# A change to a kernel

A Trainium2 kernel in Tile. Each change is traced through the code before it is run; then its result is given, and at the end why.

## The inputs

From the reference program:

~~~python
D_MODEL = 1024
BATCH = 1
SEQ = 4096
DEPTH = 1
D_MIX = D_MODEL
NORM_EPS = 1e-6
GLA_HEADS = 4
GLA_DK = 64
GLA_DV = 128
GLA_KW = GLA_HEADS * GLA_DK
GLA_VW = GLA_HEADS * GLA_DV
GLA_GATE_RANK = 16
GLA_TAU = 16.0
GLA_CHUNK = 64
RWKV_HEAD = 64
RWKV_W = D_MIX - GLA_VW
RWKV_HEADS = RWKV_W // RWKV_HEAD
RWKV_DECAY_RANK = 64
RWKV_A_RANK = 64
RWKV_GN_EPS = 64e-5
GLA_SPLITS = (GLA_KW, GLA_KW, GLA_VW, GLA_GATE_RANK, GLA_VW)
RWKV_SHIFT_SPLITS = (RWKV_W, RWKV_W, RWKV_W, RWKV_DECAY_RANK, RWKV_A_RANK)
GLA_IN = sum(GLA_SPLITS)
RWKV_SHIFT_W = sum(RWKV_SHIFT_SPLITS)
RWKV_IN = RWKV_SHIFT_W + RWKV_W
IN_WIDTH = GLA_IN + RWKV_IN
kernel_name = "hymba_gla_rwkv7_hybrid"
_drawn_inputs = setup_inputs
def setup_inputs(seed: int = 0) -> dict:
    key = jax.random.key(seed)
    ks = jax.random.split(key, 20)
    n = jax.random.normal
    L = DEPTH
    return {
        "x": n(ks[0], (BATCH, SEQ, D_MODEL), jnp.float32),
        "norm_w": 1.0 + 0.05 * n(ks[1], (L, D_MODEL), jnp.float32),
        "w_in": n(ks[2], (L, D_MODEL, IN_WIDTH), jnp.float32) * D_MODEL ** -0.5,
        "gla_gate_up": n(ks[3], (L, GLA_GATE_RANK, GLA_KW), jnp.float32) * GLA_GATE_RANK ** -0.5,
        "gla_gate_bias": 0.1 * n(ks[4], (L, GLA_KW), jnp.float32),
        "gla_norm_w": 1.0 + 0.05 * n(ks[5], (L, GLA_DV), jnp.float32),
        "rwkv_mu": jax.random.uniform(ks[6], (L, RWKV_SHIFT_W), jnp.float32),
        "rwkv_w0": jax.random.uniform(ks[7], (L, RWKV_W), jnp.float32, -6.0, -1.0),
        "rwkv_w_up": 0.1 * n(ks[8], (L, RWKV_DECAY_RANK, RWKV_W), jnp.float32),
        "rwkv_a0": 0.1 * n(ks[9], (L, RWKV_W), jnp.float32),
        "rwkv_a_up": 0.1 * n(ks[10], (L, RWKV_A_RANK, RWKV_W), jnp.float32),
        "rwkv_k_k": 0.85 + 0.05 * n(ks[11], (L, RWKV_W), jnp.float32),
        "rwkv_k_a": 1.0 + 0.05 * n(ks[12], (L, RWKV_W), jnp.float32),
        "rwkv_r_k": 0.1 * n(ks[13], (L, RWKV_HEADS, RWKV_HEAD), jnp.float32),
        "rwkv_ln_w": 1.0 + 0.05 * n(ks[14], (L, RWKV_W), jnp.float32),
        "rwkv_ln_b": 0.02 * n(ks[15], (L, RWKV_W), jnp.float32),
        "w_out": n(ks[16], (L, D_MIX, D_MODEL), jnp.float32) * D_MIX ** -0.5,
        "final_norm_w": 1.0 + 0.05 * n(ks[17], (D_MODEL,), jnp.float32),
    }
def setup_inputs(seed=0):
    import zlib
    import numpy as np
    out = dict(_drawn_inputs(seed))
    spreads = {}
    factors = {'gla_gate_bias': 3.511,
     'gla_norm_w': 2.685,
     'rwkv_w_up': 4.182,
     'rwkv_a0': 4.006,
     'rwkv_k_k': 3.057,
     'rwkv_k_a': 2.926,
     'rwkv_ln_w': 3.357,
     'rwkv_ln_b': 7.878}
    for name, (base, spread) in spreads.items():
        noise = np.random.default_rng([zlib.crc32(name.encode()), seed]).standard_normal(out[name].shape)
        drawn = base * np.exp(spread * noise) if base else spread * noise
        out[name] = __import__('jax').numpy.asarray(drawn.astype(out[name].dtype))
    for name, factor in factors.items():
        out[name] = (out[name] * factor).astype(out[name].dtype)
    return out
~~~

## The kernel

This version passes the check below.

~~~python
import math
from contextlib import ExitStack
import concourse.bass as bass
import concourse.tile as tile
from concourse import bass_isa, mybir
from concourse.masks import make_identity
from concourse._compat import with_exitstack
F32 = mybir.dt.float32
F16 = mybir.dt.float16
I32 = mybir.dt.int32
U8 = mybir.dt.uint8
AF = mybir.ActivationFunctionType
ALU = mybir.AluOpType
AX = mybir.AxisListType
PSUM = bass.MemoryType.PSUM
DRAM = bass.MemoryType.DRAM
P = 128
DM = 1024
KT = 8
TB = 512
C = 64
NW = {"r": 4, "g": 3, "o": 2}
NSA = 1
NXR = 2
NEWTON = {"a": "a", "g": "a", "c": "c"}
NM = {"g": 5, "r": 5}
STEP = 4
LAG = 2.3
XL = 0.0
PB = {"inr": 1, "ing": 1, "ino": 1, "ch": 1, "y": 1, "ab": 2, "g": 1}
NC = TB // C
DECAY = math.exp(-0.5)
W_WA = 0
W_R, W_RK, W_RV, W_RG = 1, 5, 9, 13
W_Q, W_K, W_V, W_GG = 17, 19, 21, 25
NWT = 29
PK_MU = 0
PK_W0 = 13
PK_A0 = 17
PK_KK = 21
PK_KA = 25
PK_RK = 29
PK_LW = 33
PK_LB = 37
PK_GB = 41
PK_GN = 43
PK_NW = 44
PK_FN = 52
NPK = 60
CK_BONES = 0
CK_GONES = 32
CK_C64 = 64
CK_MC = 128
CK_MG = 256
CK_SM = 384
CK_GM = 896
NCK = 1408
@with_exitstack
def hymba_kernel(ctx, tc, xT, wt, wg, wo, wua, gup, pk, ck, out):
    nc = tc.nc
    nc.scalar.preload_act_table_set("exp_and_others")
    NT = out.shape[1]
    NB = NT // TB
    one = ctx.enter_context(tc.tile_pool(name="one", bufs=1))
    wp = ctx.enter_context(tc.tile_pool(name="wp", bufs=1))
    big = ctx.enter_context(tc.tile_pool(name="big", bufs=1))
    un = ctx.enter_context(tc.tile_pool(name="un", bufs=1))
    rt = ctx.enter_context(tc.tile_pool(name="rt", bufs=1))
    dr = ctx.enter_context(tc.tile_pool(name="dr", bufs=1, space=DRAM))
    psp = ctx.enter_context(tc.tile_pool(name="psp", bufs=1, space=PSUM))
    TABLES = ("pkt", "scl", "invs", "hinv", "mu_s", "omu_s", "carry", "wosc", "woinv", "gnh")
    now = [0.0]
    streams = []
    ready, used, busy = {}, {}, {}
    def parts(ap):
        if ap.tensor.name.rsplit("_", 1)[0] in TABLES:
            return []
        if ap.space == DRAM:
            return [(ap.tensor.name, 0)]
        a = ap.start_partition()
        return [(ap.tensor.name, h) for h in range(a // 64, (a + ap.shape[0] - 1) // 64 + 1)]
    def place(eng, t, d):
        q = busy.setdefault(eng, [])
        while q and q[0][1] < now[0] - 100:
            q.pop(0)
        i = 0
        for i, (a, e) in enumerate(q):
            if t + d <= a:
                break
            t = max(t, e)
        else:
            i = len(q)
        q.insert(i, (t, t + d))
        return t
    def account(eng, out, ins, d, lag):
        rdy = lambda k: (lambda r: r[0] - 0.1 if r[1] == eng and eng in "VSG" else r[0])(ready.get(k, (0.0, "")))
        t = max([0.0] + [rdy(k) for a in ins for k in parts(a)]
                + [used.get(k, 0.0) for k in parts(out)]
                + [rdy(k) for k in parts(out) if eng != "T"])
        if eng == "T":
            t = max(t, now[0])
            now[0] = t + d
        else:
            t = place(eng, t, d)
        for a in ins:
            for k in parts(a):
                used[k] = max(used.get(k, 0.0), t + d + 0.1)
        for k in parts(out):
            ready[k] = (t + d + lag, eng)
    RATE = {"V": (0.07, 1 / 960), "S": (0.2, 1 / 1400), "G": (0.07, 1.6 / 960)}
    class Engine:
        def __init__(self, name, eng):
            self.name, self.eng = name, eng
        def __getattr__(self, op):
            f = getattr(self.eng, op)
            def call(*a, **kw):
                aps = [x for x in list(a) + list(kw.values()) if isinstance(x, bass.AP)]
                if aps:
                    o, ins = aps[0], aps[1:]
                    n = max(math.prod(x.shape) // max(x.shape[0], 1) for x in aps)
                    if self.name == "T":
                        r = ins[-1] if op == "matmul" else ins[0]
                        n = math.prod(r.shape) // r.shape[0] if op == "matmul" else r.shape[0]
                        account("T", o, ins, n * (4 if r.dtype == F32 else 1) / 2400, 0.25)
                    elif self.name == "D":
                        b = math.prod(o.shape) * (2 if o.dtype == F16 else 4)
                        account("D", o, ins, max(0.06, b / 3.6e5), LAG)
                    else:
                        fix, per = RATE[self.name]
                        account(self.name, o, ins, fix + n * per, 0.2)
                return f(*a, **kw)
            return call
    def after(*what):
        t = 0.0
        for x in what:
            if isinstance(x, tuple):
                r = ring.get((x[0], F32))
                for i in range(x[1] if r else 0):
                    y = r[1][(r[0] + i) % len(r[1])]
                    t = max([t] + [used.get(k, 0.0) for k in parts(y)])
            else:
                t = max([t] + [ready.get(k, (0.0, ""))[0] for k in parts(x)])
        return t
    def spawn(gen, prio):
        streams.append([prio, 0.0, None, gen])
    def run():
        while streams:
            can = [s for s in streams if s[2] is None or s[2]()]
            go = [s for s in can if s[1] <= now[0]]
            if not go:
                now[0] = min(s[1] for s in can)
                continue
            s = min(go, key=lambda s: s[0])
            try:
                y = next(s[3])
            except StopIteration:
                streams.remove(s)
                continue
            s[1], s[2] = (now[0], y) if callable(y) else (y, None)
    V, S, G, T, D = (Engine(n, e) for n, e in (("V", nc.vector), ("S", nc.scalar), ("G", nc.gpsimd), ("T", nc.tensor), ("D", nc.sync)))
    ring = {}
    def sb(pool, shape, dt, tag, bufs=1):
        key = (tag, dt)
        if key not in ring:
            ring[key] = [0, [pool.tile(shape, dt, tag=f"{tag}_{i}", name=f"{tag}_{i}") for i in range(bufs)]]
        r = ring[key]
        t = r[1][r[0] % len(r[1])]
        r[0] += 1
        return t
    def tmp():
        return sb(rt, [P, TB], F32, "xr", NXR)
    f4 = lambda t: t.rearrange("p (c t) -> p c t", c=4)
    f3 = lambda t: t.rearrange("p (c t) -> p c t", c=NC)
    xp = [[sb(big, [P, 2, 2, TB], F16, f"x16_{i}_{k}") for k in range(KT // 2)] for i in range(2)]
    x16 = [[x[k // 2][:, k % 2] for k in range(KT)] for x in xp]
    mfree = {k: [sb(big, [P, TB], F32, f"mg{k}{i}") for i in range(n)] for k, n in NM.items()}
    xfirst = (mfree["g"] + mfree["r"])[:KT]
    wot = lambda: sb(wp, [P, 2, KT, P], F16, "wo", NW["o"])
    for k in range(KT):
        D.dma_start(xfirst[k], xT[P * k:P * k + P, 0:TB])
    pkt = sb(one, [P, NPK], F32, "pkt")
    D.dma_start(pkt, pk)
    mc = sb(one, [P, 4, P], U8, "mc")
    mg = sb(one, [P, 4, P], U8, "mg")
    bones = sb(one, [P, 32], F32, "bones")
    gones = sb(one, [P, 32], F32, "gones")
    c64 = sb(one, [P, 64], F32, "c64")
    smask = sb(one, [P, TB], U8, "smask")
    gmask = sb(one, [P, TB], U8, "gmask")
    D.dma_start(bones, ck[:, CK_BONES:CK_BONES + 32])
    D.dma_start(gones, ck[:, CK_GONES:CK_GONES + 32])
    D.dma_start(c64, ck[:, CK_C64:CK_C64 + 64])
    ident = sb(one, [P, P], F32, "ident")
    make_identity(nc, ident)
    wuat = sb(one, [P, 512], F32, "wuat")
    D.dma_start(wuat, wua)
    gupt = sb(one, [P, 256], F32, "gupt")
    G.memset(gupt, 0.0)
    for g in range(4):
        D.dma_start(gupt[32 * g:32 * g + 16, :], gup)
    half_p = sb(one, [P, 12], F32, "half_p")
    V.tensor_scalar_mul(half_p, pkt[:, PK_W0:PK_W0 + 12], 0.5)
    hka = sb(one, [P, 8], F32, "hka")
    V.tensor_scalar_mul(hka[:, 0:4], pkt[:, PK_KA:PK_KA + 4], 0.5)
    V.tensor_scalar(hka[:, 4:8], pkt[:, PK_KA:PK_KA + 4], -0.5, 1.0, ALU.mult, ALU.add)
    omu = sb(one, [P, 13], F32, "omu")
    V.tensor_scalar(omu, pkt[:, PK_MU:PK_MU + 13], -1.0, 1.0, ALU.mult, ALU.add)
    mu_s = sb(one, [P, 13], F32, "mu_s")
    omu_s = sb(one, [P, 13], F32, "omu_s")
    invs = sb(one, [P, 32], F32, "invs")
    hinv = sb(one, [P, 32], F32, "hinv")
    carry = sb(one, [P, 13], F32, "carry")
    V.memset(carry, 0.0)
    gnh = sb(one, [P, 4], F32, "gnh")
    Sst = [sb(one, [P, 64], F32, f"Sst{p}") for p in range(4)]
    Gst = [sb(one, [P, P], F32, f"Gst{j}") for j in range(2)]
    for t in Sst + Gst:
        G.memset(t, 0.0)
    NBUF = 2
    De = [sb(un, [P, NC, P], F32, f"De{i}") for i in range(NBUF)]
    Do = [sb(un, [P, NC, P], F32, f"Do{i}") for i in range(NBUF)]
    Nb = [sb(un, [P, NC, P], F32, f"Nb{i}") for i in range(NBUF)]
    TT = [sb(un, [P, NC, 64], F32, f"TT{i}") for i in range(NBUF)]
    SC = [sb(un, [P, 4, P], F32, f"SC{i}") for i in range(1)]
    for i in range(NBUF):
        G.memset(De[i], 0.0)
        V.memset(Do[i], 0.0)
        G.memset(Nb[i], 0.0)
        V.memset(TT[i], 0.0)
    G.memset(SC[0], 0.0)
    def pow2(mx, s_out, i_out):
        b = sb(rt, [P, 4], F32, "pw", 4)
        V.tensor_scalar_max(b[:, 0:1], mx, 1e-30)
        V.tensor_scalar(b[:, 1:2].bitcast(I32), b[:, 0:1].bitcast(I32), 0x7F800000, None, ALU.bitwise_and)
        V.tensor_scalar(s_out.bitcast(I32), b[:, 1:2].bitcast(I32), -1.0, float(268 << 23), ALU.mult, ALU.add)
        V.tensor_scalar(i_out.bitcast(I32), b[:, 1:2].bitcast(I32), float(-(14 << 23)), None, ALU.add)
    def absmax_scale(src, s_out, i_out):
        m = sb(rt, [P, 2], F32, "am", 4)
        V.tensor_reduce(m[:, 0:1], src, op=ALU.max, axis=AX.XY if len(src.shape) == 3 else AX.X, apply_absolute_value=True)
        G.partition_all_reduce(m[:, 1:2], m[:, 0:1], P, bass_isa.ReduceOp.absmax)
        pow2(m[:, 1:2], s_out, i_out)
    raws = [xp[1][i].rearrange("p k a t -> p (k a t)").bitcast(F32).rearrange("p (k t) -> p k t", k=KT) for i in range(4)]
    hls = [wot(), wot()]
    wdr = [dr.tile([2, P, KT, P], F16, tag=f"wdr{i}", name=f"wdr{i}") for i in range(NWT + KT)]
    wgs = sb(one, [P, 2, KT, 32], F16, "wgs")
    scl = sb(one, [P, 40], F32, "scl")
    wosc = sb(one, [P, KT], F32, "wosc")
    woinv = sb(one, [P, KT], F32, "woinv")
    nwx = sb(one, [P, 10], F32, "nwx")
    split_done = set()
    def split(src, sc, h, l):
        S.activation(h, src, AF.Copy, scale=sc)
        V.scalar_tensor_tensor(l, src, sc, h, ALU.mult, ALU.subtract)
    def get_w(i, st="g"):
        if i not in split_done:
            yield lambda: i in split_done
        if st == "o":
            if done["W"] < NWT + KT:
                yield lambda: done["W"] == NWT + KT
            w = wot()
            w = [w[:, 0], w[:, 1]]
        else:
            w = [sb(wp, [P, KT, P], F16, "w" + st, NW[st]) for _ in range(2)]
        for a in range(2):
            D.dma_start(w[a], wdr[i][a])
        return w
    def load_raw(n, i):
        D.dma_start(raws[n % 4], wt[i] if i < NWT else wo[i - NWT])
    def split_w(n, i):
        raw, hl = raws[n % 4], hls[n % 2]
        if i >= NWT:
            k = i - NWT
            absmax_scale(raw, wosc[:, k:k + 1], woinv[:, k:k + 1])
            split(raw, wosc[:, k:k + 1], hl[:, 0], hl[:, 1])
        else:
            iv = invs[:, i:i + 1]
            absmax_scale(raw, scl[:, i:i + 1], iv)
            split(raw, scl[:, i:i + 1], hl[:, 0], hl[:, 1])
            V.tensor_scalar(iv, iv, nwx[:, 9:10], 0.125 if W_Q <= i < W_K else 1.0, ALU.mult, ALU.mult)
            if W_R <= i < W_RG or i == W_WA:
                j = i - 1 if i else 12
                V.tensor_tensor(mu_s[:, j:j + 1], pkt[:, j:j + 1], iv, ALU.mult)
                V.tensor_tensor(omu_s[:, j:j + 1], omu[:, j:j + 1], iv, ALU.mult)
            elif i >= W_GG or W_RG <= i < W_Q:
                V.tensor_scalar_mul(hinv[:, i:i + 1], iv, 0.5)
                if i >= W_GG:
                    h = i - W_GG
                    V.tensor_tensor(gnh[:, h:h + 1], hinv[:, i:i + 1], pkt[:, PK_GN:PK_GN + 1], ALU.mult)
        D.dma_start(wdr[i].rearrange("a p k t -> p a (k t)"), hl.rearrange("p a k t -> p a (k t)"))
        split_done.add(i)
        done["W"] += 1
    def w_order():
        a = [W_WA] + [w + p for p in range(4) for w in (W_RK, W_R, W_RV, W_RG)]
        g = [x for j in range(2) for x in (W_K + j, W_Q + j, W_V + 2 * j, W_V + 2 * j + 1, W_GG + 2 * j, W_GG + 2 * j + 1)]
        o = []
        while a or g:
            o += a[:3] + g[:2]
            a, g = a[3:], g[2:]
        return o + [NWT + n for n in range(KT)]
    def newton(src, mul, add, mx, st):
        v = sb(rt, [P, P], F32, "nv" + NEWTON[st])
        y = sb(rt, [P, P], F32, "ny" + st)
        t = sb(rt, [P, P], F32, "nt" + NEWTON[st])
        if mx is not None:
            V.tensor_scalar_max(v, src, mx)
        else:
            V.tensor_scalar(v, src, mul, add, ALU.mult, ALU.add)
        V.tensor_scalar(t.bitcast(I32), v.bitcast(I32), 1, None, ALU.logical_shift_right)
        V.tensor_scalar(y.bitcast(I32), t.bitcast(I32), -1.0, float(0x5F1FFFF9), ALU.mult, ALU.add)
        for a, c in ((-0.703952253, 1.681913948), (-0.5, 1.5000003)):
            V.tensor_tensor(t, y, y, ALU.mult)
            V.scalar_tensor_tensor(t, t, a, v, ALU.mult, ALU.mult)
            V.scalar_tensor_tensor(y, t, c, y, ALU.add, ALU.mult)
        return y
    def stat_mm(ps, ones, src):
        for g in range(4):
            T.matmul(ps[32 * g:32 * g + 32, 0:P], lhsT=ones, rhs=src[:, P * g:P * g + P], start=True, stop=True)
    def bcast(rows, heads, o, st):
        d = sb(dr, [heads, 4, P], F32, "bcd" + st, 2)
        if heads == 2:
            D.dma_start(d.rearrange("h g t -> g h t"), rows[0:P:16])
        else:
            D.dma_start(d[0], rows[0:P:32])
        n = P // heads
        D.dma_start(o, d.rearrange("h g t -> h (g t)").unsqueeze(1).broadcast_to((heads, n, TB)))
    def pbank(tag):
        return sb(psp, [P, TB], F32, tag, PB[tag])
    def x_block(b):
        acc = sb(rt, [P, TB], F32, "xacc")
        for k in range(KT):
            xr = sb(rt, [P, TB], F32, "xr", NXR)
            if b > 0:
                D.dma_start(xr, xT[P * k:P * k + P, TB * b:TB * b + TB])
            x = xr if b > 0 else xfirst[k]
            if k == 0:
                S.activation(acc, x, AF.Square)
            else:
                S.activation(xr, x, AF.Square)
                (G if b > 0 else V).tensor_tensor(acc, acc, xr, ALU.add)
        yield after(acc, ("ino", 1))
        ps = pbank("ino")
        stat_mm(ps, gones, acc)
        y = newton(ps[:, 0:P], 1.0 / DM, 1e-6, None, "g")
        rb = sb(rt, [P, TB], F32, "xacc")
        bcast(y, 1, rb, "x")
        xs = x16[b % 2]
        for k in range(KT):
            if b > 0:
                t = sb(rt, [P, TB], F32, "xr", NXR)
                D.dma_start(t, xT[P * k:P * k + P, TB * b:TB * b + TB])
            else:
                t = xfirst[k]
            V.scalar_tensor_tensor(t, t, nwx[:, k:k + 1], rb, ALU.mult, ALU.mult)
            S.copy(xs[k][:, 0, :], t)
            V.tensor_tensor(xs[k][:, 1, :], t, xs[k][:, 0, :], ALU.subtract)
        done["X0"] += 1
        yield now[0]
    def proj(w, xs, st="g"):
        yield after(w[0], xs[STEP - 1], ("in" + st, 1))
        ps = pbank("in" + st)
        for n, (a, c) in enumerate(((0, 0), (0, 1), (1, 0))):
            for k in range(KT):
                if k % STEP == 0 and n + k > 0:
                    yield after(w[a], xs[k + STEP - 1])
                T.matmul(ps, lhsT=w[a][:, k, :], rhs=xs[k][:, c, :], start=(n == 0 and k == 0), stop=(n == 2 and k == KT - 1))
        return ps
    def shift(ps, j, o):
        a = sb(rt, [P, TB + 1], F32, "sa", NSA)
        S.copy(a[:, 0:1], carry[:, j:j + 1])
        S.activation(a[:, 1:TB + 1], ps, AF.Copy, scale=mu_s[:, j:j + 1])
        V.scalar_tensor_tensor(o, ps, omu_s[:, j:j + 1], a[:, 0:TB], ALU.mult, ALU.add)
        S.copy(carry[:, j:j + 1], a[:, TB:TB + 1])
        return o
    lo, hi = slice(0, 64), slice(64, 128)
    def rwkv_ab(u, p, b, xs, WA):
        de, do, nb, tt = De[u % NBUF], Do[u % NBUF], Nb[u % NBUF], TT[u % NBUF]
        cs_ = slice(P * p, P * p + P)
        tA = lambda tag, n=1: sb(rt, [P, TB], F32, tag, n)
        rk = shift((yield from proj((yield from get_w(W_RK + p, "r")), xs, "r")), 4 + p, tA("rk"))
        rn = tA("rn")
        S.activation(rn, rk, AF.Square, scale=pkt[:, PK_KK + p:PK_KK + p + 1])
        yield after(("ab", 1))
        pz = pbank("ab")
        T.matmul(pz, lhsT=wuat[0:64, cs_], rhs=WA[0:64, :], start=True, stop=True)
        E = tA("E")
        S.activation(E, pz, AF.Tanh, scale=0.5, bias=half_p[:, p:p + 1])
        G.tensor_scalar(E, E, 0.5, 0.5, ALU.mult, ALU.add)
        V.tensor_tensor_scan(E, smask, E, 0.0, ALU.mult, ALU.add)
        EP = sb(rt, [P, NC, C + 1], F32, "EP", 1)
        G.memset(EP[:, :, 0:1], 1.0)
        S.activation(EP[:, :, 1:C + 1], f3(E), AF.Exp, scale=-DECAY)
        S.activation(E, E, AF.Exp, scale=DECAY)
        EM = f3(E)
        PC = sb(rt, [P, NC, 1], F32, "PC", 3)
        V.tensor_copy(PC, EP[:, :, C:C + 1])
        yield after(("ab", 1))
        pa = pbank("ab")
        T.matmul(pa, lhsT=wuat[64:128, cs_], rhs=WA[64:128, :], start=True, stop=True)
        ta = tA("ta")
        S.activation(ta, pa, AF.Tanh, scale=0.5, bias=half_p[:, 4 + p:5 + p])
        kf = tA("kf")
        G.tensor_scalar(kf, ta, hka[:, p:p + 1], hka[:, 4 + p:5 + p], ALU.mult, ALU.add)
        V.tensor_tensor(kf, kf, rk, ALU.mult)
        yield after(rn, ("ab", 1))
        pst = pbank("ab")
        stat_mm(pst, bones, rn)
        bcast(newton(pst[:, 0:P], None, None, 1e-24, "a"), 2, rn, "a")
        V.scalar_tensor_tensor(rn, rk, pkt[:, PK_KK + p:PK_KK + p + 1], rn, ALU.mult, ALU.mult)
        V.scalar_tensor_tensor(ta, ta, 1.0, rn, ALU.add, ALU.mult)
        r = shift((yield from proj((yield from get_w(W_R + p, "r")), xs, "r")), p, tA("r"))
        bk = sb(un, [P, NC, P], F32, "bk", 2)
        yield lambda: done["C"] >= u - 1
        for q_, d_ in ((lo, de), (hi, do)):
            V.tensor_tensor(d_[q_, :, 64:128], f3(r)[q_], EP[q_, :, 1:C + 1], ALU.mult)
        for q_, ob, ok in ((lo, lo, hi), (hi, hi, lo)):
            V.tensor_tensor(bk[q_, :, ok], f3(kf)[q_], EM[q_], ALU.mult)
        V.scalar_tensor_tensor(r, r, pkt[:, PK_RK + p:PK_RK + p + 1], kf, ALU.mult, ALU.mult)
        for q_, d_ in ((lo, de), (hi, do)):
            V.tensor_tensor(d_[q_, :, 0:64], f3(rn)[q_], EP[q_, :, 0:C], ALU.mult)
        for q_, ob, ok in ((lo, lo, hi), (hi, hi, lo)):
            V.scalar_tensor_tensor(bk[q_, :, ob], f3(ta)[q_], -0.5, EM[q_], ALU.mult, ALU.mult)
        v = shift((yield from proj((yield from get_w(W_RV + p, "r")), xs, "r")), 8 + p, tA("v"))
        yield after(r, ("ab", 1))
        pst = pbank("ab")
        stat_mm(pst, bones, r)
        brow = sb(rt, [P, P], F32, "brow", 1)
        S.copy(brow, pst[:, 0:P])
        bv = tA("bv", 2)
        bcast(brow, 2, bv, "b")
        V.tensor_tensor(bv, bv, v, ALU.mult)
        yield after(bk, de, do, ("ab", 2))
        for c0 in range(0, NC, 4):
            pe = f4(pbank("ab"))
            po = f4(pbank("ab"))
            for i in range(4):
                T.matmul(pe[:, i, :], lhsT=bk[0:64, c0 + i, :], rhs=de[0:64, c0 + i, :], start=True, stop=True)
                T.matmul(po[:, i, :], lhsT=bk[64:128, c0 + i, :], rhs=do[64:128, c0 + i, :], start=True, stop=True)
            cc = slice(c0, c0 + 4)
            V.copy_predicated(nb[0:64, cc, :], mc[0:64], pe[0:64])
            V.copy_predicated(nb[64:128, cc, :], mc[64:128], po[64:128])
            V.copy_predicated(de[64:128, cc, :], mc[64:128], pe[64:128])
            V.copy_predicated(do[0:64, cc, :], mc[0:64], po[0:64])
            yield after(("ab", 2))
        F = sb(rt, [P, 1024], F32, "f4", 1).rearrange("p (k t) -> p k t", k=32)
        nd = sb(dr, [4, NC, 32, 32], F32, "nd", 2)
        for q in range(4):
            h = 32 * (q % 2)
            D.dma_start(nd[q].rearrange("c j i -> j c i"), nb[32 * q:32 * q + 32, :, h:h + 32])
        D.dma_start(F, nd.rearrange("q c j i -> (q c) (j i)").unsqueeze(0).broadcast_to((4, 32, 1024)))
        Tc = sb(rt, [P, 8, 32], F32, "Tc", 1)
        tm = sb(rt, [P, 8, 32], F32, "tm", 1)
        G.memset(Tc, 0.0)
        for g in range(4):
            G.memset(Tc[32 * g:32 * g + 32].rearrange("p m i -> p (m i)")[:, g:256:36], 1.0)
        for j in range(31):
            m, w = j // 4 + 1, 31 - j
            G.tensor_tensor(tm[:, :m, :w], Tc[:, :m, j:j + 1].broadcast_to((P, m, w)),
                            F[:, j:j + 1, j + 1:].broadcast_to((P, m, w)), ALU.mult)
            G.tensor_tensor(Tc[:, :m, j + 1:], Tc[:, :m, j + 1:], tm[:, :m, :w], ALU.add)
        td = sb(dr, [8, 4, 32, 32], F32, "td", 2)
        for g in range(4):
            D.dma_start(td[:, g].rearrange("m q i -> q m i"), Tc[32 * g:32 * g + 32])
        for q in range(4):
            h = 32 * (q % 2)
            D.dma_start(tt[32 * q:32 * q + 32, :, h:h + 32],
                              td[:, :, NC * q:NC * q + NC].rearrange("m g c i -> (m g) c i"))
        for c0 in range(0, NC, 4):
            yield after(("ab", 1))
            pt = f4(pbank("ab"))
            for i in range(4):
                T.transpose(pt[:, i, :], bk[:, c0 + i, :], ident)
            S.copy(bk[:, c0:c0 + 4, :], pt)
        yield after(v, ("ab", 1))
        sv = sb(un, [P, NC, 2, 64], F32, "sv", 2)
        pv = pbank("ab").rearrange("p (c t) -> p c t", c=NC)
        for c in range(NC):
            t_ = slice(C * c, C * c + C)
            T.matmul(pv[64:128, c, :], lhsT=v[0:64, t_], rhs=c64[0:64, :], start=True, stop=True)
            T.matmul(pv[0:64, c, :], lhsT=v[64:128, t_], rhs=c64[64:128, :], start=True, stop=True)
        S.copy(sv[64:128, :, 0, :], pv[64:128])
        S.copy(sv[0:64, :, 1, :], pv[0:64])
        i = W_RG + p
        pg = yield from proj((yield from get_w(i, "r")), xs, "r")
        tg = tA("rgs", 2)
        S.activation(tg, pg, AF.Tanh, scale=hinv[:, i:i + 1])
        V.scalar_tensor_tensor(tg, tg, 1.0, pg, ALU.add, ALU.mult)
        units[u] = (de, do, nb, tt, sv, bk, PC, bv, tg)
        done["A"] += 1
    def rwkv_c(p, b, mgt, st_):
        de, do, nb, tt, sv, bkt, PC, bv, tg = st_
        Ta = sb(rt, [P, NC, 32], F32, "Ta", 1)
        Vs = sb(rt, [P, NC, 32], F32, "Vs", 1)
        yield after(tt, nb)
        for q0 in (0, 64):
            V.transpose(Ta[q0:q0 + 32], tt[q0:q0 + 32, :, 0:32])
        yield after(Ta, ("y", 1))
        pl = pbank("y").rearrange("p (a c t) -> p a c t", a=2, c=NC)
        for c in range(NC):
            for q0 in (0, 64):
                T.matmul(pl[q0 + 32:q0 + 64, 0, c, :], lhsT=nb[q0:q0 + 32, c, 32:64], rhs=Ta[q0:q0 + 32, c, :],
                         start=True, stop=True)
        for q0 in (0, 64):
            V.tensor_copy(Vs[q0 + 32:q0 + 64], pl[q0 + 32:q0 + 64, 0])
        yield after(Vs)
        for c in range(NC):
            for q0 in (0, 64):
                T.matmul(pl[q0:q0 + 32, 1, c, :], lhsT=Vs[q0 + 32:q0 + 64, c, :], rhs=tt[q0 + 32:q0 + 64, c, 32:64],
                         start=True, stop=True)
        for q0 in (0, 64):
            S.copy(tt[q0:q0 + 32, :, 32:64], pl[q0:q0 + 32, 1])
        yield after(tt, bkt, sv, ("y", 1))
        py = pbank("y").rearrange("p (c t) -> p c t", c=NC)
        st = Sst[p]
        S.copy(sv[0:64, 0, 0, :], st[0:64])
        V.tensor_copy(sv[64:128, 0, 1, :], st[64:128])
        dd = ((lo, de, 0), (hi, do, 1))
        for c in range(NC):
            pc = pbank("ch").rearrange("p (a t) -> p a t", a=8)
            for q_, d_, e in dd:
                T.matmul(pc[q_, 0, :], lhsT=d_[:, c, 0:64], rhs=sv[:, c, e, :], start=True, stop=True)
            us = sb(rt, [P, 64], F32, "us", 2)
            S.copy(us, pc[:, 0, :])
            for q_, d_, e in dd:
                T.matmul(py[q_, c, :], lhsT=sv[:, c, e, :], rhs=d_[:, c, 64:128], start=True, stop=False)
            psd = sb(rt, [P, 64], F32, "psd", 2)
            for q_, d_, e in dd:
                S.activation(psd[q_], sv[q_, c, e, :], AF.Copy, scale=PC[q_, c])
            yield after(us) + XL
            for q_, d_, e in dd:
                T.matmul(pc[q_, 1, :], lhsT=tt[q_, c, :], rhs=us[q_], start=True, stop=True)
            S.copy(sv[lo, c, 0, :], pc[lo, 1, :])
            S.copy(sv[hi, c, 1, :], pc[hi, 1, :])
            yield after(sv) + XL
            for q_, d_, e in dd:
                T.matmul(pc[q_, 2, :], lhsT=bkt[:, c, q_], rhs=sv[:, c, e, :], start=True, stop=True)
            for q_, d_, e in dd:
                T.matmul(py[q_, c, :], lhsT=sv[q_, c, e, :], rhs=nb[q_, c, 64:128], start=False, stop=True)
            for q_, d_, e in dd:
                dst = sv[q_, c + 1, e, :] if c < NC - 1 else st[q_]
                V.scalar_tensor_tensor(dst, pc[q_, 2, :], PC[q_, c], psd[q_], ALU.mult, ALU.add)
            yield after(sv, ("ch", 1)) + XL
        y = sb(rt, [P, TB], F32, "cy")
        rs = sb(rt, [P, TB], F32, "crs")
        S.copy(y, py.rearrange("p c t -> p (c t)"))
        S.activation(rs, y, AF.Square)
        yield after(rs, ("ch", 1))
        pst = pbank("ch")
        stat_mm(pst, bones, rs)
        bcast(newton(pst[:, 0:P], 1.0 / 64, 64e-5, None, "c"), 2, rs, "c")
        V.tensor_tensor(y, y, rs, ALU.mult)
        V.scalar_tensor_tensor(y, y, pkt[:, PK_LW + p:PK_LW + p + 1], bv, ALU.mult, ALU.add)
        i = W_RG + p
        G.tensor_scalar(y, y, pkt[:, PK_LB + p:PK_LB + p + 1], hinv[:, i:i + 1], ALU.add, ALU.mult)
        yield lambda: len(mfree["r"]) > 0
        mgt[4 + p] = mfree["r"].pop(0)
        V.tensor_tensor(mgt[4 + p], y, tg, ALU.mult)
        absmax(mgt, 4 + p)
        done["C"] += 1
    def gla_lr(xs):
        yield after(wgs, xs[KT - 1], ("g", 1))
        pr = pbank("g")
        for n, (a, c) in enumerate(((0, 0), (0, 1), (1, 0))):
            for k in range(2):
                for g in range(4):
                    T.matmul(pr[32 * g:32 * g + 32, :], lhsT=wgs[:, a, 2 * g + k, :], rhs=xs[2 * g + k][:, c, :],
                             start=(n == 0 and k == 0), stop=(n == 2 and k == 1))
                yield now[0]
        glr = sb(rt, [P, TB], F32, "glr")
        S.activation(glr, pr, AF.Copy, scale=invs[:, NWT:NWT + 1])
        return glr
    gla = {}
    def gla_proj(j, b, xs):
        n = 2 * b + j
        tG = lambda tag, n=1: sb(rt, [P, TB], F32, tag, n)
        g = gla[n] = {}
        i = W_K + j
        pkk = yield from proj((yield from get_w(i)), xs)
        yield lambda: done["GE"] > n
        ki = g["ki"] = f4(tG("ki"))
        V.scalar_tensor_tensor(ki, f4(pkk), invs[:, i:i + 1], g["bc"], ALU.mult, ALU.mult)
        i = W_Q + j
        pq = yield from proj((yield from get_w(i)), xs)
        qi = g["qi"] = f4(tG("qi"))
        V.scalar_tensor_tensor(qi, f4(pq), invs[:, i:i + 1], g["ep"], ALU.mult, ALU.mult)
        vt = g["vt"] = sb(un, [P, 4, 2 * P], F32, "vt", 1)
        for m in range(2):
            i = W_V + 2 * j + m
            w = yield from get_w(i)
            yield after(w[0], w[1], ("ing", 1))
            ps = f4(pbank("ing"))
            for t in range(4):
                for m_, (a, c) in enumerate(((0, 0), (0, 1), (1, 0))):
                    for k in range(KT):
                        T.matmul(ps[:, t, :], lhsT=xs[k][:, c, P * t:P * t + P], rhs=w[a][:, k, :],
                                 start=(m_ == 0 and k == 0), stop=(m_ == 2 and k == KT - 1))
                    if t < 3 or m_ < 2:
                        yield now[0]
            S.activation(vt[:, :, P * m:P * m + P], ps, AF.Copy, scale=invs[:, i:i + 1])
        done["GV"] += 1
        for e in range(2):
            i = W_GG + 2 * j + e
            pg = yield from proj((yield from get_w(i)), xs)
            yield lambda: done["GH"] >= 2 * n + e - 1
            tg = g[e] = tG("gg", 2)
            S.activation(tg, pg, AF.Tanh, scale=hinv[:, i:i + 1])
            V.scalar_tensor_tensor(tg, tg, 1.0, pg, ALU.add, ALU.mult)
            done["GG"] += 1
    def gla_pair(j, b, mgt, glr):
        n = 2 * b + j
        tG = lambda tag, n=1: sb(rt, [P, TB], F32, tag, n)
        gb = pkt[:, PK_GB + j:PK_GB + j + 1]
        yield after(glr, ("g", 1))
        pz = pbank("g")
        T.matmul(pz, lhsT=gupt[:, P * j:P * j + P], rhs=glr, start=True, stop=True)
        bc, ep = tG("gbc"), tG("gep")
        V.tensor_scalar(bc, pz, gb, 0.0, ALU.add, ALU.min)
        S.activation(ep, pz, AF.Abs, bias=gb)
        S.activation(ep, ep, AF.Exp, scale=-1.0)
        S.activation(ep, ep, AF.Ln, bias=1.0)
        G.tensor_tensor(bc, bc, ep, ALU.subtract)
        V.tensor_tensor_scan(bc, gmask, bc, 0.0, ALU.mult, ALU.add)
        bc, ep = f4(bc), f4(ep)
        nm = sb(rt, [P, 4, 4], F32, "nm", 2)
        mid = bc[:, :, 63:64].rearrange("p c o -> p (c o)")
        G.tensor_scalar(nm[:, 0], mid, -1.0 / 16, None, ALU.mult)
        G.tensor_scalar(nm[:, 1], mid, 1.0 / 16, None, ALU.mult)
        S.activation(nm[:, 2], mid, AF.Exp, scale=1.0 / 16)
        for c in range(4):
            S.activation(ep[:, c], bc[:, c], AF.Exp, scale=1.0 / 16, bias=nm[:, 0, c:c + 1])
            S.activation(bc[:, c], bc[:, c], AF.Exp, scale=-1.0 / 16, bias=nm[:, 1, c:c + 1])
        V.tensor_copy(nm[:, 3], ep[:, :, P - 1:P].rearrange("p c o -> p (c o)"))
        V.tensor_tensor(nm[:, 2, 1:4], nm[:, 2, 1:4], nm[:, 3, 0:3], ALU.mult)
        yield lambda: n in gla
        g = gla[n]
        g["bc"], g["ep"] = bc, ep
        done["GE"] += 1
        yield lambda: done["GV"] > n
        ki, qi, vt = g["ki"], g["qi"], g["vt"]
        kt, sm = bc, ep
        yield after(ki, ("g", 1))
        pt = f4(pbank("g"))
        for c in range(4):
            T.transpose(pt[:, c, :], ki[:, c, :], ident)
        S.copy(kt, pt)
        yield after(kt, vt, ("g", 1))
        pd = f4(pbank("g"))
        for c in range(4):
            for e in range(2):
                q_ = slice(64 * e, 64 * e + 64)
                T.matmul(pd[q_, c, :], lhsT=kt[:, c, q_], rhs=vt[:, c, P * e:P * e + P], start=True, stop=True)
        gs = Gst[j]
        t = gs
        for c in range(4):
            S.activation(sm[:, c], t, AF.Copy, scale=nm[:, 2, c:c + 1])
            o = sb(rt, [P, P], F32, "gt", 2)
            V.scalar_tensor_tensor(o, t, nm[:, 2, c:c + 1], pd[:, c, :], ALU.mult, ALU.add)
            t = o
        S.activation(gs, t, AF.Copy, scale=nm[:, 3, 3:4])
        for e in range(2):
            h = 2 * j + e
            q_ = slice(64 * e, 64 * e + 64)
            yield after(qi, ki, ("g", 1))
            sc = SC[0]
            pp = f4(pbank("g"))
            for c in range(4):
                T.matmul(pp[:, c, :], lhsT=ki[q_, c, :], rhs=qi[q_, c, :], start=True, stop=True)
            V.copy_predicated(sc, mg, pp)
            yield after(sc, sm, vt, ("g", 1))
            po = f4(pbank("g"))
            for c in range(4):
                T.matmul(po[:, c, :], lhsT=vt[:, c, P * e:P * e + P], rhs=sc[:, c, :], start=True, stop=False)
                T.matmul(po[:, c, :], lhsT=sm[q_, c, :], rhs=qi[q_, c, :], start=False, stop=True)
            o, rs = tG("go"), tG("grs")
            S.copy(o, po.rearrange("p c t -> p (c t)"))
            S.activation(rs, o, AF.Square)
            yield after(rs, ("g", 1))
            pst = pbank("g")
            stat_mm(pst, gones, rs)
            bcast(newton(pst[:, 0:P], 1.0 / P, 1e-6, None, "g"), 1, rs, "g")
            V.scalar_tensor_tensor(o, o, gnh[:, h:h + 1], rs, ALU.mult, ALU.mult)
            yield lambda: len(mfree["g"]) > 0 and done["GG"] > 2 * n + e
            mgt[h] = mfree["g"].pop(0)
            V.tensor_tensor(mgt[h], o, g[e], ALU.mult)
            absmax(mgt, h)
            done["GH"] += 1
        gla.pop(n)
    def absmax(mgt, k):
        V.tensor_reduce(mgt[KT][:, k:k + 1], mgt[k], op=ALU.max, axis=AX.X, apply_absolute_value=True)
    def out_block(b, mgt):
        am = sb(rt, [P, 4], F32, "oam", 2)
        absmax_scale(mgt[KT], am[:, 0:1], am[:, 1:2])
        mh = x16[b % 2]
        for k in range(KT):
            S.activation(mh[k][:, 0, :], mgt[k], AF.Copy, scale=am[:, 0:1])
            V.scalar_tensor_tensor(mh[k][:, 1, :], mgt[k], am[:, 0:1], mh[k][:, 0, :], ALU.mult, ALU.subtract)
        acc = sb(rt, [P, TB], F32, "xacc")
        for n in range(KT):
            w = yield from get_w(NWT + n, "o")
            ps = yield from proj(w, mh, "o")
            iv = sb(rt, [P, 1], F32, "iv", 4)
            V.tensor_tensor(iv, am[:, 1:2], woinv[:, n:n + 1], ALU.mult)
            xr = sb(rt, [P, TB], F32, "xr", NXR)
            D.dma_start(xr, xT[P * n:P * n + P, TB * b:TB * b + TB])
            V.scalar_tensor_tensor(mgt[n], ps, iv, xr, ALU.mult, ALU.add)
            if n == 0:
                S.activation(acc, mgt[n], AF.Square)
            else:
                S.activation(xr, mgt[n], AF.Square)
                G.tensor_tensor(acc, acc, xr, ALU.add)
        yield after(acc, ("ino", 1))
        pst = pbank("ino")
        stat_mm(pst, gones, acc)
        rs = sb(rt, [P, TB], F32, "xacc")
        bcast(newton(pst[:, 0:P], 1.0 / DM, 1e-6, None, "g"), 1, rs, "g")
        for n in range(KT):
            V.scalar_tensor_tensor(mgt[n], mgt[n], pkt[:, PK_FN + n:PK_FN + n + 1], rs, ALU.mult, ALU.mult)
            D.dma_start(out[P * n:P * n + P, TB * b:TB * b + TB], mgt[n])
            mfree["g" if n < 4 else "r"].append(mgt[n])
        yield now[0]
    done = dict.fromkeys(("A", "C", "G", "GE", "GV", "GG", "GH", "O", "X", "X0", "W"), 0)
    absmax_scale(pkt[:, PK_NW:PK_NW + KT], nwx[:, 8:9], nwx[:, 9:10])
    V.tensor_scalar(nwx[:, 0:KT], pkt[:, PK_NW:PK_NW + KT], nwx[:, 8:9], 1.0 / 32, ALU.mult, ALU.mult)
    V.tensor_scalar_mul(nwx[:, 9:10], nwx[:, 9:10], 32.0)
    raw = sb(rt, [P, 1024], F32, "f4", 1).rearrange("p (k t) -> p k t", k=KT)[:, :, 0:16]
    D.dma_start(raw, wg)
    iv = invs[:, NWT:NWT + 1]
    absmax_scale(raw, scl[:, NWT:NWT + 1], iv)
    V.tensor_tensor(iv, iv, nwx[:, 9:10], ALU.mult)
    G.memset(wgs, 0.0)
    split(raw, scl[:, NWT:NWT + 1], wgs[:, 0, :, 0:16], wgs[:, 1, :, 0:16])
    units = {}
    mgts = [[None] * KT + [sb(one, [P, KT], F32, f"mxs{b % 3}")] for b in range(NB)]
    def masks():
        for m_, o_ in ((smask, CK_SM), (gmask, CK_GM)):
            mt = tmp()
            D.dma_start(mt, ck[:, o_:o_ + TB])
            V.tensor_copy(m_, mt)
        mtmp = tmp().rearrange("p (a i) -> p a i", a=4)[:, 0:2]
        D.dma_start(mtmp, ck[:, CK_MC:CK_MC + 256].rearrange("p (m i) -> p m i", m=2))
        for i in range(4):
            V.tensor_copy(mc[:, i, :], mtmp[:, 0, :])
            V.tensor_copy(mg[:, i, :], mtmp[:, 1, :])
    def stream_w():
        o = w_order()
        for n in range(4):
            load_raw(n, o[n])
        yield lambda: done["X0"] > 0
        masks()
        for n, i in enumerate(o):
            split_w(n, i)
            if n + 4 < len(o):
                load_raw(n + 4, o[n + 4])
            yield after(hls[n % 2])
    def stream_x():
        for b in range(NB):
            yield lambda: done["O"] >= b - 1 and (b == 0 or done["A"] > 4 * b - 4 and done["W"] == NWT + KT)
            yield from x_block(b)
            done["X"] += 1
    def stream_a():
        for b in range(NB):
            yield lambda: done["X"] > b
            xs = x16[b % 2]
            WA = shift((yield from proj((yield from get_w(W_WA, "r")), xs, "r")), 12, sb(rt, [P, TB], F32, "wa"))
            S.activation(WA[0:64, :], WA[0:64, :], AF.Tanh)
            for p in range(4):
                yield from rwkv_ab(4 * b + p, p, b, xs, WA)
    def stream_c():
        for u in range(4 * NB):
            yield lambda: done["A"] > u
            yield from rwkv_c(u % 4, u // 4, mgts[u // 4], units.pop(u))
    def stream_p():
        for b in range(NB):
            yield lambda: done["X"] > b
            for j in range(2):
                yield lambda: done["GH"] >= 4 * b + 2 * j
                yield from gla_proj(j, b, x16[b % 2])
    def stream_g():
        for b in range(NB):
            yield lambda: done["X"] > b
            glr = yield from gla_lr(x16[b % 2])
            for j in range(2):
                yield from gla_pair(j, b, mgts[b], glr)
            done["G"] += 1
    def stream_o():
        for b in range(NB):
            yield lambda: done["C"] >= 4 * b + 4 and done["G"] > b and done["X"] >= min(b + 2, NB)
            yield from out_block(b, mgts[b])
            done["O"] += 1
    with tc.manual_schedule(engines={mybir.EngineType.PE}):
        for prio, gen in enumerate((stream_c(), stream_g(), stream_a(), stream_x(), stream_o(), stream_p(), stream_w())):
            spawn(gen, prio)
        run()
def _layout(d):
    import numpy as np
    f = lambda n: np.asarray(d[n])[0]
    x = np.asarray(d["x"])[0]
    w = f("w_in")
    RW = 1552
    cols = [np.r_[RW + 1536:RW + 1664]]
    for o in (RW, RW + 512, RW + 1024, RW + 1664):
        cols += [np.arange(o + P * p, o + P * p + P) for p in range(4)]
    for o, n in ((0, 2), (256, 2), (512, 4), (1040, 4)):
        cols += [np.arange(o + P * p, o + P * p + P) for p in range(n)]
    kp = lambda a: np.ascontiguousarray(a.reshape(KT, P, a.shape[1]).transpose(1, 0, 2))
    wt = np.stack([kp(w[:, c]) for c in cols])
    wg = kp(w[:, 1024:1040])
    wo = np.stack([kp(f("w_out")[:, P * n:P * n + P]) for n in range(KT)])
    wua = np.concatenate([f("rwkv_w_up"), f("rwkv_a_up")], 0)
    col = lambda a: np.asarray(a).reshape(-1, P).T
    mu = f("rwkv_mu")
    pk = np.concatenate([col(mu[:1536]), col(mu[1536:]), col(f("rwkv_w0")), col(f("rwkv_a0")), col(f("rwkv_k_k")),
                         col(f("rwkv_k_a")), col(f("rwkv_r_k")), col(f("rwkv_ln_w")), col(f("rwkv_ln_b")),
                         col(f("gla_gate_bias")), col(f("gla_norm_w")), col(f("norm_w")),
                         col(d["final_norm_w"])], 1)
    i = np.arange(P)
    ck = np.zeros((P, NCK), np.float32)
    ck[:64, CK_BONES] = 1
    ck[64:, CK_BONES + 16] = 1
    ck[:, CK_GONES] = 1
    ck[:, CK_C64:CK_C64 + 64] = np.tile(np.eye(64) - 1.0 / 64, (2, 1))
    j, t = i[:, None] % 64, np.arange(64)[None]
    ck[:, CK_MC:CK_MC + 64] = t > j
    ck[:, CK_MC + 64:CK_MC + 128] = t >= j
    ck[:, CK_MG:CK_MG + 128] = i[None] >= i[:, None]
    ck[:, CK_SM:CK_SM + TB] = np.arange(TB) % C != 0
    ck[:, CK_GM:CK_GM + TB] = np.arange(TB) % P != 0
    return {"xT": x.T, "wt": wt, "wg": wg, "wo": wo, "wua": wua, "gup": f("gla_gate_up"), "pk": pk, "ck": ck}
def kernel(**inputs):
    import numpy as _np
    import concourse.bacc as _bacc
    import concourse.tile as _tile
    from concourse import mybir as _mybir
    from concourse.bass_utils import run_bass_kernel_spmd as _run
    nc = _bacc.Bacc("TRN2", target_bir_lowering=False, num_devices=1)
    arrays, args = {}, []
    for name, a in _layout(inputs).items():
        a = _np.ascontiguousarray(a)
        arrays[f"in_{name}_dram"] = a
        args.append(nc.dram_tensor(f"in_{name}_dram", a.shape, _mybir.dt.from_np(a.dtype), kind="ExternalInput").ap())
    nt = inputs["x"].shape[1]
    args.append(nc.dram_tensor("out_0_dram", (DM, nt), F32, kind="ExternalOutput").ap())
    with _tile.TileContext(nc, schedule_with_timeline_sim=True) as tc:
        hymba_kernel(tc, *args)
    r = _run(nc, [arrays], core_ids=[0])
    got = r.results[0]["out_0_dram"]
    return _np.ascontiguousarray(got.T)[None]
~~~

## The check

Each version is built for the chip and then run in the instruction-level simulator with its race detector on. The run must end, and the outputs must be finite and agree with the reference within bounds. A version can fail by a data race, a semaphore race, a deadlock, NaN or inf, wrong values, a read of memory that it has not written, or a refusal by the build. The simulator fills memory that was never written with NaN and refuses most reads of bytes that still belong to an earlier tile. Tile gives a tile its slot at its first write; tiles of one tag take their slots in the order in which the code first writes them, while other ready work may be reordered; a deadlock over slots is found when the kernel is built.

## Change 1, to the kernel above

~~~diff
--- before.py
+++ after.py
@@ -27,6 +27,7 @@
 STEP = 4
 LAG = 2.3
 XL = 0.0
+PACE = 6.0
 PB = {"inr": 1, "ing": 1, "ino": 1, "ch": 1, "y": 1, "ab": 2, "g": 1}
 NC = TB // C
 DECAY = math.exp(-0.5)
@@ -312,9 +313,9 @@
             V.scalar_tensor_tensor(t, t, a, v, ALU.mult, ALU.mult)
             V.scalar_tensor_tensor(y, t, c, y, ALU.add, ALU.mult)
         return y
-    def stat_mm(ps, ones, src):
+    def stat_mm(ps, ones, src, first=True, last=True):
         for g in range(4):
-            T.matmul(ps[32 * g:32 * g + 32, 0:P], lhsT=ones, rhs=src[:, P * g:P * g + P], start=True, stop=True)
+            T.matmul(ps[32 * g:32 * g + 32, 0:P], lhsT=ones, rhs=src[:, P * g:P * g + P], start=first, stop=last)
     def bcast(rows, heads, o, st):
         d = sb(dr, [heads, 4, P], F32, "bcd" + st, 2)
         if heads == 2:
@@ -327,19 +328,25 @@
         return sb(psp, [P, TB], F32, tag, PB[tag])
     def x_block(b):
         acc = sb(rt, [P, TB], F32, "xacc")
+        if b == 0:
+            ps = pbank("ino")
         for k in range(KT):
             xr = sb(rt, [P, TB], F32, "xr", NXR)
             if b > 0:
                 D.dma_start(xr, xT[P * k:P * k + P, TB * b:TB * b + TB])
             x = xr if b > 0 else xfirst[k]
-            if k == 0:
+            if b == 0:
+                S.activation(xr, x, AF.Square)
+                stat_mm(ps, gones, xr, k == 0, k == KT - 1)
+            elif k == 0:
                 S.activation(acc, x, AF.Square)
             else:
                 S.activation(xr, x, AF.Square)
-                (G if b > 0 else V).tensor_tensor(acc, acc, xr, ALU.add)
-        yield after(acc, ("ino", 1))
-        ps = pbank("ino")
-        stat_mm(ps, gones, acc)
+                G.tensor_tensor(acc, acc, xr, ALU.add)
+        if b > 0:
+            yield after(acc, ("ino", 1))
+            ps = pbank("ino")
+            stat_mm(ps, gones, acc)
         y = newton(ps[:, 0:P], 1.0 / DM, 1e-6, None, "g")
         rb = sb(rt, [P, TB], F32, "xacc")
         bcast(y, 1, rb, "x")
@@ -452,11 +459,12 @@
         G.memset(Tc, 0.0)
         for g in range(4):
             G.memset(Tc[32 * g:32 * g + 32].rearrange("p m i -> p (m i)")[:, g:256:36], 1.0)
+        E = V if u == 4 * NB - 1 else G
         for j in range(31):
             m, w = j // 4 + 1, 31 - j
-            G.tensor_tensor(tm[:, :m, :w], Tc[:, :m, j:j + 1].broadcast_to((P, m, w)),
+            E.tensor_tensor(tm[:, :m, :w], Tc[:, :m, j:j + 1].broadcast_to((P, m, w)),
                             F[:, j:j + 1, j + 1:].broadcast_to((P, m, w)), ALU.mult)
-            G.tensor_tensor(Tc[:, :m, j + 1:], Tc[:, :m, j + 1:], tm[:, :m, :w], ALU.add)
+            E.tensor_tensor(Tc[:, :m, j + 1:], Tc[:, :m, j + 1:], tm[:, :m, :w], ALU.add)
         td = sb(dr, [8, 4, 32, 32], F32, "td", 2)
         for g in range(4):
             D.dma_start(td[:, g].rearrange("m q i -> q m i"), Tc[32 * g:32 * g + 32])
@@ -750,7 +758,7 @@
             split_w(n, i)
             if n + 4 < len(o):
                 load_raw(n + 4, o[n + 4])
-            yield after(hls[n % 2])
+            yield max(after(hls[n % 2]), PACE * n)
     def stream_x():
         for b in range(NB):
             yield lambda: done["O"] >= b - 1 and (b == 0 or done["A"] > 4 * b - 4 and done["W"] == NWT + KT)
~~~

### Trace

1. The hunks, in order.
- `PACE = 6.0`: new Python constant.
- `stat_mm` gains `first` and `last`, passed on as `start` and `stop`.
- `x_block`: for `b == 0`, `ps = pbank("ino")` is taken before the loop. Each `k` squares `xfirst[k]` into `xr` (tags `xr_0`, `xr_1`) and adds four matmuls into `ps[32g:32g+32, 0:128]`. `acc` (tag `xacc_0`) is no longer written in block 0, and its `yield after(acc, ("ino", 1))` is gone.
- `rwkv_ab`: `E = V if u == 4 * NB - 1 else G` selects the engine of the 31-trip loop on `tm`, `Tc`, `F`.
- `stream_w`: the yield becomes `max(after(hls[n % 2]), PACE * n)`.

2. Other callers of `stat_mm`. All pass three arguments, so `start=True, stop=True` as before. For `b > 0` the sequence is the old one, with the add on `G`.

3. Accumulation flags in block 0. The output of group `g` is partitions 32g to 32g+31, columns 0 to 127, of one 2 KiB bank. Does one group's `start` clear another group's written-bits? The Trainium skill, page "PSUM — Partial Sum Buffer", states that a first matmul clears the bits of the whole bank, but only on the 32-partition quadrants it writes. It also states that groups in different quadrants of one bank are independent.
- k=0: g=0 to 3 each start, clear their own quadrant, overwrite and set bits on columns 0 to 127. `gones` is `[P, 32]`, so M=32, exactly one quadrant.
- k=1 and k=4: `start=False`, bits set, each group adds.
- k=7: adds with `stop=True`.
The page warns about two open groups in one bank and quadrant. Here each quadrant holds one group.

4. Can another stream's matmul enter the bank mid-group? The `for k` loop has no yield when `b == 0`, so all 32 matmuls are traced in a row. The other user of `"ino"` is `out_block`, which `stream_o` gates on `done["C"] >= 4`, long after. The skill page "TensorE: Matmul & The Clock Gate" states that matmuls start and end in program order. All 32 use K=128 from partition 0, so they share one row tile; only the column tile differs.

5. Value. Before: `ps[32g, t]` = sum over partitions of `acc[:, 128g+t]`, with `acc` the sum over k of x². After: the sum over k of the partition sums of `xr`. Both are the sum over all 1024 features, in fp32, in a different order of addition. Column 0 of `gones` is ones and the rest zero, so all 128 partitions get finite values. `newton` reads `ps[:, 0:P]` with `1.0 / DM`, and `bcast` takes rows 0, 32, 64, 96. The operands are fp32 SBUF with PSUM output, N=128, under the 512 limit.

6. Reuse of `xr` in block 0, `NXR = 2`. k=0 writes `xr_0`, k=1 `xr_1`, k=2 `xr_0` again, k=7 `xr_1`. Is the k=2 write ordered after the four k=0 matmul reads? `sb` returns the same tile object, so Tile records write-after-read on it, and read-after-write from `S.activation(xr, ...)` to the matmuls. ScalarE at k=2 depends only on matmuls traced earlier, and these depend on ScalarE at k=0: no cycle on the manually ordered PE queue. The ring still advances 8 times, as `sb` ran at k=0 before too. `masks()` calls `tmp()` only after `done["X0"] > 0`.

7. `xfirst` is read by the squares and then overwritten by `V.scalar_tensor_tensor(t, t, nwx..., rb, ...)`. These are tracked accesses of one tile, with the eight DMAs at the top as first writers. The square at k=0 now goes to `xr_0` rather than `acc`, leaving `xfirst[0]` intact either way.

8. Unwritten `acc` in block 0. Who writes `xacc_0` first? `acc` and `rb` are the same tile, as the ring has one entry. Nothing reads it in the block-0 loop. `bcast(y, 1, rb, "x")` fills all `[128, 512]` by DMA before the first read by the `scalar_tensor_tensor`. That DMA is the first write.

9. The removed yield. `after` only returns a model time for choosing trace order; it emits no instruction. Without it `stream_x` traces block 0 in one go to `done["X0"] += 1`. Priority 3 runs it before `stream_w` (priority 6) has issued `load_raw`. Does this damage `raws`? They alias `xp[1]`, while block 0 writes `x16[0]`, that is `xp[0]`. Block 1 writes `xp[1]` only once `done["W"] == NWT + KT`. The raw loads merely queue later.

10. The name `E`. It shadows the tile `E = tA("E")`. Is the tile used afterwards? `EM = f3(E)` is taken before, its last uses are the `bk` writes above the loop, and `f3` is a lambda on its argument with no closure on `E`. After the loop come `td`, `tt`, `bk`, `sv`, `tg`; none names `E`.

11. VectorE for u=31 (NB = 4096/512 = 8). 
- j=0: m=1, w=31, `F[:, 0:1, 1:]`.
- j=15: m=4, w=16.
- j=30: m=8, w=1, `Tc[:, :8, 30:31]`.
All operands are fp32 SBUF, 3-D, starting at partition 0. The skill page "VectorE: DVE Perf Modes" ties the hang and the compiler refusal to two SBUF inputs starting at different partitions, which does not occur. Zero steps from `broadcast_to` lie in free dims only; dim 0 is still the partition step. `RATE` holds `"V"`. The new edges run from the GpSimd memsets of `Tc`, the previous unit's GpSimd accesses of `tm` and the DMA into `F` to VectorE, then VectorE to VectorE through `tm` and `Tc`, then to the `td` DMAs. That page warns that same-engine read-after-write needs a semaphore; Tile derives these from tile accesses. `tm[:, :m, :w]` is written on each trip before the add reads the same slice. Within `rwkv_ab`, the VectorE calls just above the loop are the `copy_predicated` calls, on full quadrant-aligned halves.

12. `PACE`. The yield gives a float, at most 6.0 × 36 = 216. Can `run` stall with `can` empty? `stream_w` has `s[2] = None` during its loop, so it stays in `can`, and `now[0]` jumps to its time. Consumers wait on `i in split_done` or `done["W"]`, so later splitting only delays them. Does a new interleaving break a shared buffer? `hls` holds both `wo` ring entries until `done["W"] == 37`, which `get_w("o")` checks. `pw` and `am` are filled and consumed within one unyielding call, as are the `newton` tiles with their `bcast`. `gbc`/`gep` of the next pair are traced by the same stream after the previous pair, and `ki` is gated by `done["GE"]` and `done["GH"]`. `xacc` spans yields in `out_block` and `x_block`: `x_block(b+2)` needs `done["O"] >= b+1`, and `out_block(b)` needs `done["X"] >= b+2`, so they never overlap. Every tile has its own tag and a fixed slot, so slot waits cannot form.

13. Weighing. No fault is certain on any schedule. The riskiest new access is the four interleaved accumulation groups in the `"ino"` bank, closed by `ps[32 * g:32 * g + 32, 0:P]` with `start` only at `k == 0`. Lesser risks are the broadcast operands on VectorE at u=31 and the changed trace order from `PACE`, which the `done` gates hold. The forecast is that the version passes.

Verdict before the run: it passes the check (chance of passing: 88 in 100).

### Result

The version read memory that it had not written, or went out of bounds.

~~~text
RuntimeError: Attempt to read data for sbuf tensor gnh_0_140 (id: 43) accessed memory that's uninitialized
~~~

## Trying a fix

The message names an uninitialized read of `gnh`. Column h of `gnh` is written only by `split_w` for weight `W_GG + h`. `gla_pair` traces its read, `V.scalar_tensor_tensor(o, o, gnh[:, h:h + 1], rs, ...)`, one line before the yield on `done["GG"] > 2 * n + e`; until then only `done["GV"]` holds it. `w_order` puts the last V weight of pair 0 at n=9 and its GG weights at n=13 and 14, so `PACE * n` spaces them from 54 to 78 and 84. The norm is likely traced in that gap, before the write; Tile then has no earlier write to wait for. Step 12 missed this consumer. The read must follow the split in trace order. The existing gate guarantees it, since `done["GG"]` rises after `get_w`; moving it keeps `PACE`.

~~~diff
--- before.py
+++ after.py
@@ -686,6 +686,6 @@
             stat_mm(pst, gones, rs)
             bcast(newton(pst[:, 0:P], 1.0 / P, 1e-6, None, "g"), 1, rs, "g")
+            yield lambda: len(mfree["g"]) > 0 and done["GG"] > 2 * n + e
             V.scalar_tensor_tensor(o, o, gnh[:, h:h + 1], rs, ALU.mult, ALU.mult)
-            yield lambda: len(mfree["g"]) > 0 and done["GG"] > 2 * n + e
             mgt[h] = mfree["g"].pop(0)
             V.tensor_tensor(mgt[h], o, g[e], ALU.mult)
~~~

`done["GG"] > 2 * n + e` implies that the weight was split, so the write of its `gnh` column is traced first. The gate itself is unchanged and `gla_proj` needs only earlier `done["GH"]` counts, so no new cycle arises. `o` and `rs` stay live across the yield, but only this stream uses their tags. The other scale columns are read after `get_w`. A fault hidden behind this read remains the main risk. Chance of passing: 88 in 100.

The patched version passed the check.

The run confirms that moving the gate above the `gnh` read passes the check; it was not run on a chip. It does not test `PACE` alone. The patch cures the fault and keeps the whole change, giving up only that multiply's freedom to be traced before the gate.

Corrections: "54 to 78 and 84" should be 48, 72 and 78, since split n follows the yield of n-1. "only `done["GV"]`" is false at `e == 1`, where the gate of `e == 0` has also passed. "needs only earlier `done["GH"]` counts" omits `done["GE"] > n`, met earlier. "The other scale columns are read after `get_w`" leaves out `invs[:, NWT:NWT + 1]`, written before the streams start.

## Why change 1 failed

The deciding rule comes from the code: `run()` fixes the trace order, and a read traced before its write has no writer to wait for. Before the change, the read was protected only by `stream_w` running ahead in model time. For j=1 the same gap exists: the splits of weights 24, 27 and 28 start no earlier than 138, 156 and 162. A chip would be harmed too: stale SBUF bytes would scale that head's block-0 output.

The trace in hindsight. Step 12 went wrong: "Consumers wait on `i in split_done` or `done["W"]`, so later splitting only delays them." It assumed this of every product of `split_w` without listing them. Listing `invs`, `mu_s`, `omu_s`, `hinv`, `woinv` and `gnh` against their readers in other streams shows that the columns `split_w` writes in all but `gnh` are read only after a `get_w` of the same index. `gnh` is also listed in `TABLES`, whose tiles `parts` is meant to leave out of the timing model.

Step 9 dismissed the later `load_raw` with "merely queue later", though that can also delay the splits. In step 12, 216 bounds only the `PACE` term of the `max`, and the gate of `out_block` is `min(b + 2, NB)`. Step 11 gave different start partitions as the condition of the hang; the page names different start quadrants for the hang and start partitions only for the compiler's refusal, and neither occurs here. Step 13 repeated that "the `done` gates hold" and weighed the PSUM groups as the main risk; the run failed on the trace order that `PACE` changed. The PSUM flags in step 3 and the loop counts in step 11 recount correctly.

To carry over. When a change alters the pacing of a producer or a consumer generator in a kernel whose trace order is chosen by a Python scheduler, list every tile that the producer writes, small scale tables included. Check that each first read in another stream is traced after that write in every order that the scheduler may choose, for instance below a yield whose condition implies the write.
